# A change to a kernel

A Trainium2 kernel in Tile. Each change is traced through the code before it is run; then its result is given, and at the end why.

## The inputs

From the reference program:

~~~python
D_MODEL = 1024
BATCH = 1
SEQ = 512
DEPTH = 2
N_META = 16
HEAD_DIM = 64
D_MIX = D_MODEL
GROUP_W = D_MIX // 4
N_HEADS = GROUP_W // HEAD_DIM
D_FF = 4 * D_MODEL
RET_CHUNK = 64
GLA_CHUNK = 16
ROPE_BASE = 10000.0
RWKV_DECAY_RANK = 64
RWKV_A_RANK = 64
RWKV_V_RANK = 32
RWKV_G_RANK = 160
S5_CH = 16
S5_GROUPS = GROUP_W // S5_CH
S5_STATE = 64
NORM_EPS = 1e-6
RWKV_LN_EPS = 64e-5
RET_COLS = 4 * GROUP_W
HGRN_COLS = 4 * GROUP_W
RWKV_SPLITS = (GROUP_W, GROUP_W, GROUP_W, RWKV_DECAY_RANK, RWKV_A_RANK, RWKV_G_RANK)
RWKV_COLS = sum(RWKV_SPLITS)
S5_COLS = GROUP_W
N_IN = RET_COLS + HGRN_COLS + RWKV_COLS + S5_COLS
kernel_name = 'hybrid_parallel_heads_ret_hgrn2_rwkv7_s5'
_first_inputs = setup_inputs
_narrow_inputs = setup_inputs
~~~

The reference program's inputs, by name, type and shape:

~~~text
x: float32 [1, 512, 1024]
meta_tokens: float32 [16, 1024]
norm_mix_g: float32 [2, 1024]
w_in: float32 [2, 1024, 3360]
hgrn_lb_logits: float32 [2, 256]
hgrn_norm_g: float32 [2, 64]
rwkv_mu: float32 [2, 1056]
rwkv_w0: float32 [2, 256]
rwkv_w_up: float32 [2, 64, 256]
rwkv_a0: float32 [2, 256]
rwkv_a_up: float32 [2, 64, 256]
rwkv_g_up: float32 [2, 160, 256]
rwkv_k_k: float32 [2, 256]
rwkv_k_a: float32 [2, 256]
rwkv_r_k: float32 [2, 4, 64]
rwkv_ln_w: float32 [2, 256]
rwkv_ln_b: float32 [2, 256]
rwkv_v0: float32 [1, 256]
rwkv_v_down: float32 [1, 256, 32]
rwkv_v_up: float32 [1, 32, 256]
s5_a_re: float32 [2, 16, 64]
s5_a_im: float32 [2, 16, 64]
s5_log_dt: float32 [2, 16]
s5_b_re: float32 [2, 16, 64, 16]
s5_b_im: float32 [2, 16, 64, 16]
s5_c_re: float32 [2, 16, 16, 64]
s5_c_im: float32 [2, 16, 16, 64]
s5_d: float32 [2, 256]
s5_glu_w: float32 [2, 256, 256]
s5_glu_b: float32 [2, 256]
w_out: float32 [2, 1024, 1024]
norm_ffn_g: float32 [2, 1024]
w_ffn_up: float32 [2, 1024, 4096]
w_ffn_down: float32 [2, 4096, 1024]
norm_f_g: float32 [1024]
~~~

## The kernel

This version passes the check below. Parts that the changes do not touch are left out, as marked.

~~~python
import math, contextlib, numpy as np
import concourse.bass as bass
import concourse.tile as tile
from concourse import mybir
F32=mybir.dt.float32; F32R=mybir.dt.float32r; U8=mybir.dt.uint8; I32=mybir.dt.int32
AF=mybir.ActivationFunctionType; ALU=mybir.AluOpType
T=528; NM=16; PADT=48; TP=576
def consts():
    c={}
    c['ident']=np.eye(128,dtype=np.float32)
    c['onesb']=np.kron(np.eye(2),np.ones((64,64))).astype(np.float32)
    s=np.arange(64)
    rho=(s[:,None]<=s[None,:]); al=(s[:,None]<s[None,:])
    c['gmask']=np.tile(np.concatenate([rho,al],1),(2,1)).astype(np.float32)
    m1=(s[:,None]//32==s[None,:]//32)&(s[:,None]%32<16)&(s[None,:]%32>=16)
    c['m1']=np.tile(m1,(2,1)).astype(np.float32)
    rows=np.arange(12)
    c['dmask']=np.repeat((rows[:,None]//4==np.arange(3)[None,:]),64,1).astype(np.float32)
    f=np.arange(128); w=np.arange(64)
    c['hmask']=np.stack([(f[:,None]//(2*m)==w[None,:]//m)&((f[:,None]//m)%2==0) for m in (1,2,4,8,16,32)],1).astype(np.float32)
    c['causal']=(f[:,None]<=f[None,:]).astype(np.float32)
    half=32
# ... lines 23 to 29 left out
    c['cs']=np.stack([cs,sn],1).astype(f32)
    g=np.ones((128,3,8)); e=np.ones((128,3,8))
    for si,(t0,C,L) in enumerate(LSEGS):
        for u in range(2*C):
            for h in range(2):
                p=-(t0+L*(u%C)+np.arange(L)+1.0)*lg[2*(u//C)+h]
                g[:L,si,2*u+h]=np.exp(p); e[:L,si,2*u+h]=64e-6*np.exp(2*p)
    c['gtab']=g.astype(f32); c['etab']=e.astype(f32)
    c['ind']=np.stack([((rows[:,None]%4)//2==a)&(rows[:,None]%2==f[None,:]//64) for a in range(2)],1).astype(np.float32)
    return c
SEGS=((0,3),(3,6),(6,9))
C05=float(np.float32(math.exp(-0.5)))
class Env:
    pass
import heapq, collections
STEP=1; WARM=6500.0; LEAST=3200.0; SWITCH=.092; KEEP=1.5; WCOLS=256; WCOST=.112; WSAFE=.4; FLB=2; NPRE=3; TURNS=10; NPS=[3,3,1,1]
class _Engine:
    def __init__(s,eng,name,sched): s.eng=eng; s.name=name; s.sched=sched
    def __getattr__(s,op):
        f=getattr(s.eng,op)
        def g(*a,**k): s.sched.record(s.name,op,f,a,k)
        return g
class _Op:
    __slots__=("e","op","f","a","k","deps","pre","cost","succ","ready","cols","nbytes","chain","label","pri","order","mode","at")
TICK=10.24/3
def _box(x):
    sh=x.tensor.shape; st=[1]*len(sh)
    for i in range(len(sh)-2,-1,-1): st[i]=st[i+1]*sh[i+1]
    o=x.offset; dims=[(s,n) for s,n in x.ap if n>1 and s]
    hi=o+sum(s*(n-1) for s,n in dims)
    lo=[]; r=o
    for s in st: lo.append(r//s); r%=s
    up=list(lo)
    for s,n in dims:
        d=next((i for i in range(len(st)) if s%st[i]==0 and sh[i]>1),None)
        if d is None or up[d]+s//st[d]*(n-1)>=sh[d]: return (o,hi,None)
        up[d]+=s//st[d]*(n-1)
    return (o,hi,tuple(zip(lo,up)))
def _meet(a,b):
    if a[0]>b[1] or b[0]>a[1]: return False
    if a[2] is None or b[2] is None: return True
    return all(p<=w and v<=q for (p,q),(v,w) in zip(a[2],b[2]))
def _within(a,b):
    if a==b: return True
    if a[2] is None or b[2] is None: return False
    return all(v<=p and q<=w for (p,q),(v,w) in zip(a[2],b[2]))
class Sched:
    def __init__(s,tc):
        s.tc=tc; nc=s.nc=tc.nc
        s.clk={n:.57 for n in ("tensor","vector","scalar","gpsimd","sync")}; s.queue=(.57,0.0); s.recent=[]; s.tiling=(None,None); s.bank={}; s.tag={}; s.idle=None
        s.prev={}; s.tags={}; s.psum=set(); s.done={}; s.label=''; s.pri=None; s.after=set()
        s.start()
        for n in s.clk: setattr(s,n,_Engine(getattr(nc,n),n,s))
    def __getattr__(s,n): return getattr(s.nc,n)
    def start(s): s.ops=[]; s.wr={}; s.rd={}; s.users={}; s.first={}
    def tile(s,pool,pn,shape,dt,name,tag,bufs,psum=False):
        x=pool.tile(shape,dt,name=name,tag=tag,bufs=bufs)
        n=x.tensor.name
        if psum: s.psum.add(n); s.bank[n]=x; s.tag[n]=tag
        s.tags.setdefault((pn,tag),(bufs,[]))[1].append(n)
        return x
    def record(s,e,op,f,a,k):
        o=_Op(); o.e=e; o.op=op; o.mode=o.at=None; o.f=f; o.a=a; o.k=k; o.succ=[]; o.cols=o.nbytes=0; o.ready=0.0; o.chain=None; o.label=s.label; o.pri=s.pri
        if s.pri is not None: s.pri+=1
        out=k["out"] if "out" in k else a[0]
        ins=[x for x in list(a)+list(k.values()) if hasattr(x,"tensor") and x is not out]
        n=1
        for d in out.shape[1:]: n*=d
        price(o,out,ins,n)
        i=len(s.ops); deps=set()
        if op=="matmul":
            t=(out.tensor.name,out.offset)
            if k.get("start"): s.first[t]=i
            else: o.chain=s.first.get(t)
        if op=="matmul" and not k.get("start") or op=="copy_predicated": ins.append(out)
        for x,w in [(y,0) for y in ins]+[(out,1)]:
            t=x.tensor.name
            b=(0,1<<40,((0,1<<40),)) if t in s.psum else _box(x)
            W=s.wr.setdefault(t,[]); R=s.rd.setdefault(t,[])
            for c,j in W:
                if j!=i and _meet(b,c): deps.add(j)
            if w:
                for c,j in R:
                    if j!=i and _meet(b,c): deps.add(j)
                s.wr[t]=[(c,j) for c,j in W if not _within(c,b)]+[(b,i)]
                s.rd[t]=[(c,j) for c,j in R if j==i or not _within(c,b)]
            else: R.append((b,i))
            u=s.users.setdefault(t,[])
            if not u or u[-1]!=i: u.append(i)
            o.ready=max(o.ready,s.done.get(t,0.0))
        o.deps=deps; o.order=s.after-deps; s.ops.append(o)
    def run(s,key,back=False):
        ops=s.ops; N=len(ops)
        clk={e:0.0 for e in s.clk} if back else dict(s.clk); hw,dma=(0.0,0.0) if back else s.queue; mode,place=s.tiling; recent=collections.deque(s.recent); act=sum(x for _,x in recent); idle=[0]*N
        ready={e:[] for e in clk}; late={e:[] for e in clk}
        left=[len(o.succ if back else o.pre) for o in ops]; at=[0.0 if back else o.ready for o in ops]; T=[0.0]*N; Z=[0.0]*N
        push=heapq.heappush; pop=heapq.heappop
        for i,o in enumerate(ops):
            if not left[i]: push(late[o.e],(at[i],i))
        for _ in ops:
            t=1e18
            for x in clk:
                p=late[x]; r=ready[x]
                while p and p[0][0]<=clk[x]:
                    i=pop(p)[1]; push(r,(key[i],i))
                u=clk[x] if r else p[0][0] if p else 1e18
                if u<t: t=u; e=x
            p=late[e]; r=ready[e]
            while p and p[0][0]<=t:
                i=pop(p)[1]; push(r,(key[i],i))
            if e!="tensor" or back: i=pop(r)[1]; o=ops[i]; c=o.cost
            else:
                x=r[0]
                if ops[x[1]].mode!=mode:
                    y=min((y for y in r if y[0]<x[0]+KEEP and ops[y[1]].mode==mode),default=None)
                    if y is not None: x=y
                if x is r[0]: pop(r)
                else: r.remove(x); heapq.heapify(r)
                i=x[1]; o=ops[i]; c=o.cost
                if s.idle is not None:
                    p=clk[e]; n=0
                    while n<32:
                        while recent and recent[0][0]<p-TICK: act-=recent.popleft()[1]
                        if p+WCOST<=t:
                            if act<WARM: recent.append((p,WCOLS)); act+=WCOLS; n+=1
                            p+=WCOST
                            continue
                        while recent and recent[0][0]<t-TICK: act-=recent.popleft()[1]
                        if act>=LEAST: break
                        recent.append((t,WCOLS)); act+=WCOLS; n+=1; t+=WCOST; p=t
                    idle[i]=n
                    if n: mode=(128,128)
                if o.mode!=mode: c+=SWITCH
                elif o.at is not None and o.at!=place: c=c/2+.006
                mode=o.mode; place=o.at
                recent.append((t,o.cols)); act+=o.cols
            T[i]=t
            if o.nbytes:
                clk[e]=t+.06
                if back: hw=max(hw,t)+max(o.cost,o.nbytes/360e3); z=hw+.65
                else: hw=max(hw,t)+o.cost; z=dma=max(dma,hw+(.784 if e=="scalar" else .65))+o.nbytes/360e3
            else:
                z=clk[e]=t+c
            Z[i]=z
            for j,l in (o.pre if back else o.succ):
                if z+l>at[j]: at[j]=z+l
                left[j]-=1
                if not left[j]: push(late[ops[j].e],(at[j],j))
        return T,Z,(clk,(hw,dma),(mode,place),list(recent),idle)
    def flush(s,turns=0):
        ops=s.ops
        last={}
        for (pn,tag),(bufs,names) in s.tags.items(): last.setdefault(pn,[]).extend(names[-bufs:])
        for (pn,tag),(bufs,names) in s.tags.items():
            for q,t in enumerate(names):
                if t not in s.users: continue
                if q>=bufs: before=[names[q-bufs]]
                else: before=last.get(pn-1,[]) if isinstance(pn,int) else []
                mine=set(s.users[t]); old=set(i for x in before for i in s.users.get(x,[])); at=max([s.done.get(x,0.0) for x in before],default=0.0)
                for i in s.users[t]:
                    if not ops[i].deps&mine: ops[i].deps|=old; ops[i].ready=max(ops[i].ready,at)
        for o in ops: o.pre=[(j,lat(ops[j],o)) for j in o.deps]+[(j,-1e9) for j in o.order]
        for i,o in enumerate(ops):
            for j,l in o.pre: ops[j].succ.append((i,l))
        chain=lambda x: [o.pri-1e9 if o.pri is not None else x[i if o.chain is None else o.chain] for i,o in enumerate(ops)]
        best=None; key=list(range(len(ops)))
        def attempt(key,n):
            nonlocal best
            for it in range(n):
                if it: key=chain([-z for z in s.run([-z for z in Z],True)[1]])
                T,Z,state=s.run(key); m=max(Z)
                if best is None or m<max(best[1]): best=T,Z,state
        attempt(key,1)
        if turns:
            best=None; attempt(chain([-z for z in s.run([-z for z in s.run(key)[1]],True)[1]]),turns)
        T,Z,(s.clk,s.queue,s.tiling,s.recent,idle)=best
        for t in s.users: s.done[t]=max(Z[i] for i in s.users[t])
        for k,i in s.keep_warm(T,idle):
            if k is None: o=ops[i]; e=o.e; x=o.f(*o.a,**o.k)
            else: e="tensor"; x=s.nc.tensor.matmul(s.bank[k][:,:WCOLS],s.idle[:,:128],s.idle[:,:WCOLS],start=True,stop=True)
            if e in s.prev: s.tc.add_manual_dep(x.ins,s.prev[e].ins.name,mybir.DependencyInfo(mybir.DependencyClass.NoSync,mybir.DependencyReason.DATA),reason="order")
            s.prev[e]=x
        s.start()
    def keep_warm(s,T,idle):
        ops=s.ops; order=sorted((t,i) for i,t in enumerate(T))
        first={}
        for t,i in order:
            o=ops[i]
            if o.e=="tensor":
                n=(o.k["out"] if "out" in o.k else o.a[0]).tensor.name
                if n not in first: first[n]=t
        free={}
        for (pn,tag),(bufs,names) in s.tags.items():
            if names[0] not in s.psum: continue
            for q,n in enumerate(names):
                if n in first:
                    old=names[q-bufs] if q>=bufs else None
                    free[n]=0.0 if old is None else s.done.get(old,0.0)
        by={}
        for n in free: by.setdefault(s.tag[n],[]).append((first[n],n))
        for x in by.values(): x.sort()
        out=[]; at=dict.fromkeys(by,0)
        for t,i in order:
            if idle[i]:
                for g,x in by.items():
                    while at[g]<len(x) and x[at[g]][0]<t: at[g]+=1
                f,n=min(((free[x[at[g]][1]],x[at[g]][1]) for g,x in by.items() if at[g]<len(x)),default=(1e9,None))
                p=t-WCOST*idle[i]
                for _ in range(idle[i]):
                    if f+WSAFE<=p: out.append((n,i))
                    p+=WCOST
            out.append((None,i))
        return out
AFTER={"vector":.07,"scalar":.05,"tensor":.165,"gpsimd":.0}
WAIT={"vector":.034,"scalar":.035,"tensor":.054,"gpsimd":.079,"sync":.02}
def lat(p,c):
    if p.nbytes: return .92
    if p.e=="tensor" and c.e=="tensor": return 0.0
    return AFTER[p.e]+(.104 if p.e==c.e=="vector" else .092 if p.e==c.e=="scalar" else WAIT[c.e])
def price(o,out,ins,n):
    e=o.e; op=o.op; d=lambda x: math.prod(x.shape[1:])
    if op=="dma_start":
        flat=all(all(p[0]==q[0]*q[1] for p,q in zip(x.ap[1:],x.ap[2:])) for x in (out,ins[0]))
        o.nbytes=4*n*out.shape[0]; o.cost=.457 if flat or out.shape[0]<64 and out.space!=ins[0].space else .63; return
    if e=="tensor":
        up=lambda x: 32 if x<=32 else 64 if x<=64 else 128
        start=lambda x: x.offset//math.prod(x.tensor.shape[1:])
        K=ins[0].shape[0]; M=out.shape[0]; o.mode=(up(K),up(M)); o.at=(start(ins[0]),start(out)) if min(o.mode)<128 else None
        w=.0045+M/1200.0
        if op=="transpose": o.cols=n*K/128.0; o.cost=w
        elif ins[0].dtype==F32R: o.cols=n*K/128.0; o.cost=max(w,n/2250.0+.004)
        else: o.cols=2*n*K/128.0; o.cost=max(2*w,n/600.0+.003)
        return
    ps=any(str(x.space).endswith(bass.MemoryType.PSUM) for x in ins)
    n=max([n]+[d(x) for x in ins])
    if e=="vector":
        if op=="tensor_tensor_scan": o.cost=.06+n*.00213
        elif op=="copy_predicated": o.cost=.06+n*.00143
        elif op=="reciprocal": o.cost=.11+n*.0063
        elif op in ("tensor_scalar","tensor_copy"): o.cost=.115+n*(.00104 if ps else .0006)
        else: o.cost=.135+n*.00103 if ps else .1+n*.00112
    elif e=="scalar": o.cost=.14+n*.00084+.06*(len(ins)>1)
    elif op=="memset": o.cost=.06+n*.00083
    elif o.k.get("op")==ALU.pow: o.cost=.19+.2035*n
    elif op=="tensor_copy": o.cost=.4+n*.00065
    else: o.cost=.37+n*(.00157 if o.k.get("op")==ALU.subtract else .00205)
def c4(x):
    return x.rearrange("p a (c t) -> p a c t",t=64)
def fl2(x):
    return x.rearrange("p u t -> p (u t)")
def fl(x):
    return x.rearrange("p a c t -> p a (c t)")
def head_rsqrt(E,tag,sq,k,nm,mx,t,u):
# ... lines 283 to 285 left out
    for c in range(k):
        for a in range(2):
            nc.tensor.matmul(p[:,c,a],sq[:,a,64*c:64*c+64],E.onesb[:,0::64],start=True,stop=True)
    nc.vector.tensor_scalar(out=t,in0=p.rearrange("p c a h -> p (c a h)"),scalar1=mx,scalar2=None,op0=ALU.max)
    nc.gpsimd.tensor_tensor(out=t,in0=t,in1=E.mhalf[0:64,0:4*k],op=ALU.pow)
    yield
# ... lines 292 to 296 left out
    for a in range(2):
        q=E.ps([128,64*k],f"hq{a}"+nm,tag)
        nc.tensor.matmul(q,E.ind[:4*k,a],u.rearrange("p c t -> p (c t)"),start=True,stop=True)
        r.append(q)
    return r
def tm_norm(E,po,P,eps,nm,center,tg,scale=1.0/64):
# ... lines 303 to 319 left out
def back(E,tag,xs,pt,n,nm):
    t=E.ps([128,n],f"bk{pt}{tag}{nm}",tag)
    for e,P,x in xs:
        E.nc.tensor.transpose(t[:,e:e+P],x[:P,128*pt:128*pt+128],E.ident[:P,:P])
    return t
LSEGS=((0,1,16),(16,2,128),(272,2,128))
def units(x,L):
    return x.rearrange("p a (c t) -> p (a c) t",t=L)
def tmajor(E,tag,src,L,nm):
    U=src.shape[1]
    p=E.ps([L,U,128],"tm"+nm,tag)
    for u in range(U): E.nc.tensor.transpose(p[:,u],src[:,u],E.ident)
    return p
def lin_attn(E,tag,sg,si,AT,Q,K,v,ds,tot,S,scale,eps,tk,tx,ty):
# ... lines 334 to 338 left out
    xf=x.rearrange("p u h d -> p (u h) d")
    if ds is not None:
        nc.gpsimd.tensor_tensor(out=xf,in0=v.rearrange("p u (h d) -> p (u h) d",h=2),in1=ds.unsqueeze(2).to_broadcast([L,2*U,64]),op=ALU.mult)
    yield
    p=E.ps([128,U,64],"kv"+sg,tag)
    for u in range(U):
        if si==2 and u%2: continue
        for hp in range(2):
            q=slice(64*hp,64*hp+64)
            mm(p[q,u],kt[:,u,q],v[:,u,q],start=True,stop=True)
    pv=p.rearrange("p (a c) d -> p a c d",a=2)
    for hp in range(2):
        q=slice(64*hp,64*hp+64)
        if si==0: nc.scalar.copy(S[q,0,:,hp],pv[q,:,0])
        else:
            for c in range(2 if si==1 else 1):
                if tot is None: TT(out=S[q,i0+c+1,:,hp],in0=S[q,i0+c,:,hp],in1=pv[q,:,c],op=ALU.add)
                else:
                    for a in range(2):
# ... lines 358 to 363 left out
    pf=po.rearrange("p u h d -> p (u h) d")
    if ds is None: nc.scalar.copy(xf,pf)
    else: TT(out=xf,in0=pf,in1=xf,op=ALU.add)
    vv=E.sb([128,2*U],"nv"+sg,"nv"+sg[0],1)[:L]
# ... lines 368 to 376 left out
def gated(E,tag,sg,si,x,g,out):
    nc=E.nc
    t0,C,L=LSEGS[si]; U=2*C
    g_,gz=g
    nc.scalar.activation(g_,gz,AF.Tanh,scale=0.5)
    nc.vector.scalar_tensor_tensor(out=g_,in0=g_,scalar=1.0,in1=gz,op0=ALU.add,op1=ALU.mult)
    p=E.ps([128,2,C*L],"bk"+sg,tag)
    for u in range(U): nc.tensor.transpose(p[:,u//C,L*(u%C):L*(u%C)+L],x[:,u].rearrange("p h d -> p (h d)"),E.ident[:L,:L])
    for a in range(2): out(a,t0,C*L,p[:,a],g_[:,a])
    yield
def states(E,tag,sg,S,k):
    if S is None:
        S=E.sb([128,k+1,2,64],f"S{sg}",tag)
        E.nc.gpsimd.memset(S[:,0],0.0)
    else: E.nc.scalar.copy(S[:,0],S[:,k])
    return S
def hgrn(E,load,par,out,layer,tag="hg"):
    nc=E.nc
    TT=nc.vector.tensor_tensor; STT=nc.vector.scalar_tensor_tensor; TS=nc.vector.tensor_scalar; ACT=nc.scalar.activation
    mm=nc.tensor.matmul
    S=E.sb([128,4,2,2,64],f"Sh{layer}","Sh"); nc.gpsimd.memset(S,0.0)
    A={}; Bd={}
# ... lines 399 to 401 left out
    for si,(t0,C,L) in enumerate(LSEGS):
# ... lines 403 to 406 left out
        Q=load("q",si,"h0"); f_=load("f",si,"h1"); v=load("i",si,"h2")
# ... lines 408 to 414 left out
        F=f_
# ... lines 416 to 418 left out
        QK=st("QK","h4")
        nc.gpsimd.tensor_tensor(out=QK,in0=Q,in1=K,op=ALU.mult)
        TT(out=Q,in0=Q,in1=F,op=ALU.mult)
        AT=A[L]; B=Bd[L]
# ... lines 423 to 425 left out
        def bd(m):
            for hp in range(2):
                q=slice(64*hp,64*hp+64)
                nc.scalar.copy(B[q,:,hp].rearrange("p u (b t) -> p u b t",t=m),Qu.rearrange("p u (b z t) -> p u b z t",z=2,t=m)[q,:,:,1])
# ... lines 430 to 432 left out
        while m<L:
            half=m==64; R=64 if half else L; nb=L//(2*m)
            if li: bd(m); yield
            P=E.ps([R,2*U,L//2],f"lv{m}{sg}",tag)
# ... lines 437 to 442 left out
            N=2*n//(2*m)
# ... lines 444 to 457 left out
        def fin(si=si,sg=sg,x=x,n=n):
            yield
            g=(E.sb([128,2,n],"g"+sg,"h1"),load("g",si,"h3"))
            yield from gated(E,tag,sg,si,x,g,lambda a,t0,w,o,g: out(a,t0,w,o,par['ng'],g))
        if si==0: first=fin()
        else:
            if si==1: yield from first
            yield from fin()
def ret(E,load,cs,out,layer,tag="mx"):
    nc=E.nc
    TT=nc.vector.tensor_tensor; STT=nc.vector.scalar_tensor_tensor; ACT=nc.scalar.activation
    mm=nc.tensor.matmul
    S=E.sb([128,4,2,2,64],f"Sr{layer}","s6"); nc.gpsimd.memset(S,0.0)
    for si,(t0,C,L) in enumerate(LSEGS):
# ... lines 472 to 478 left out
        for nm,ta,tb_ in (("q","s1","s2"),("k","s3","s10")):
            qk.append((load(nm,si,ta),load(nm+"s",si,tb_)))
        yield
        vt=E.sb([128,U,128],"tv"+sg,"s8")[:L]
# ... lines 483 to 487 left out
        Q,K=units(qk[0][0],L),units(qk[1][0],L)
        AT=E.sb([L,U,2,L],"AT"+sg,"s5")
        yield
        for u in range(U):
            P=[E.ps([L,L],f"rs{hp}{u}{sg}",tag) for hp in range(2)]
# ... lines 493 to 500 left out
def rwkv(E,load,par,wts,out,layer,vfirst,tag="rw"):
    nc=E.nc
    TT=nc.vector.tensor_tensor; STT=nc.vector.scalar_tensor_tensor; TS=nc.vector.tensor_scalar; ACT=nc.scalar.activation
    mm=nc.tensor.matmul; V=nc.vector
    c3=lambda x:x.rearrange("p a (c t) -> p (a c) t",t=64)
    def dims(i):
        c0,c1=SEGS[i]
        k=c1-c0; sg=f"L{layer}c{c0}"
        def st(shape,nm,tg=None,bufs=1): return E.sb(shape,f"{nm}_{sg}",tg or "R"+nm,bufs)
        return c0,k,64*k,64*c0,sg,4*k,2*k,st
    at=dict(early=0,rest=0,main=0,fin=0); X_={}; Y_={}
    def early():
        for sn in range(len(SEGS)):
# ... lines 514 to 537 left out
            W=st([128,2*k,65],"W")
# ... lines 539 to 549 left out
    def main():
        Zs=None
        for sn in range(len(SEGS)):
# ... lines 553 to 559 left out
            wl=st([128,2*k,1],"wl"); nc.gpsimd.tensor_copy(wl,W[:,:,64:65])
            for hp,q in enumerate(ha):
                STT(out=rv[q,:,1+hp,:],in0=c3(kk)[q],scalar=-1.0,in1=W[q,:,0:64],op0=ALU.mult,op1=ALU.mult)
                TT(out=bv[q,:,hp,:],in0=c3(aa)[q],in1=Wi[q],op=ALU.mult)
            TT(out=rav[:,:,:,0,:],in0=c4(r),in1=W[:,:,1:65].rearrange("p (a c) t -> p a c t",a=2),op=ALU.mult)
            TT(out=kx,in0=kx,in1=g_,op=ALU.mult)
            for hp,q in enumerate(ha): TT(out=bv[q,:,1-hp,:],in0=c3(kx)[q],in1=Wi[q],op=ALU.mult)
            yield
            Gm=st([128,k,4,128],"Gm")
            Gh=Gm.rearrange("p c (a h) t -> p c a h t",h=2)
            Gf=Gm.rearrange("p c h t -> p (c h) t")
            for pt in range(2):
                G=[E.ps([128,k,128],f"G{hp}{pt}{sg}",tag) for hp in range(2)]
# ... lines 573 to 578 left out
            sa=E.scr[layer][c0//3]; sd=E.sd
            for hp,q in enumerate(ha): nc.sync.dma_start(sa[:,hp::2],Gf[q,hp::2,64:128])
            X=st([4*nb,16,16],"X")
            for b in range(4):
# ... lines 583 to 588 left out
            if layer>0:
# ... lines 590 to 604 left out
                TT(out=zv,in0=vf,in1=zv,op=ALU.add)
            for hp,q in enumerate(ha): nc.scalar.copy(rv[q,:,2-hp,:],c3(zv)[q])
            bo=st([128,2,n],"bo")
            for p in range(2):
# ... lines 609 to 657 left out
            A1=st([128,H,64],"A1"); X1=st([128,H,64],"X1"); E2=st([128,H,64],"E2")
            for hp,q in enumerate(ha):
                TT(out=A1[q],in0=Gf[q,hp::2,64:128],in1=E.m1[q].unsqueeze(1).to_broadcast([64,H,64]),op=ALU.mult)
            yield
            Uu=st([128,H,64],"Uu","Rbkp"); Tat=st([128,H,64],"Tat")
            def each(nm,w,x,y):
                px=E.ps([128,H,w],nm+sg,tag)
                for j in range(nb): mm(px[ha[j%2],j//2],x(ha[j%2],j),y(ha[j%2],j//2),start=True,stop=True)
                return px
            nc.scalar.copy(X1,each("px",64,lambda q,j: A1[q,j//2],lambda q,j: Dm[q,j]))
            yield
            DX=st([128,H,32],"DX","Ru"); lo=[slice(64*hp,64*hp+32) for hp in range(2)]; hi=[slice(64*hp+32,64*hp+64) for hp in range(2)]
# ... lines 670 to 687 left out
            for c in range(k):
                S=E.ps([128,2,64],f"S{c}{sg}",tag)
                for pt in range(2):
                    for q in ha: mm(S[q,pt],Tat[q,2*c+pt],Zs[q,c,pt],start=True,stop=True)
                for hp,q in enumerate(ha): TT(out=tav[q,c,:,64*hp:64*hp+64],in0=S[q],in1=Uu[q,2*c:2*c+2],op=ALU.add)
                yield
                zp=E.ps([128,2,64],f"zp{c}{sg}",tag)
# ... lines 695 to 708 left out
                if r0 or c==k-1:
                    P=r0+64
                    xs.append((64*(c+1)-P,P,tm_norm(E,[x[:P] for x in po],P,64e-5,f"rw{c}{sg}",True,tag)))
                yield
            Y_[sn]=(xs,bo); at["main"]=sn+1
    def fin():
        for sn in range(len(SEGS)):
            nc.label=f'rf{sn}'
            c0,k,n,o0,sg,nb,H,st=dims(sn)
# ... lines 718 to 736 left out
def dve_exp(nc,out,x,w):
    V=nc.vector
    k,r,ki=w
    V.tensor_scalar(out=r,in0=x,scalar1=-87.0,scalar2=88.0,op0=ALU.max,op1=ALU.min)
    V.tensor_scalar(out=k,in0=r,scalar1=LOG2E,scalar2=12582912.0,op0=ALU.mult,op1=ALU.add)
    V.tensor_scalar(out=k,in0=k,scalar1=12582912.0,scalar2=None,op0=ALU.subtract)
# ... lines 743 to 751 left out
def dve_sincos(nc,s,c,x,w):
    V=nc.vector
# ... lines 754 to 756 left out
    P=2*math.pi
# ... lines 758 to 775 left out
def cmul(V,or_,oi,ar,ai,br,bi,t):
    V[0].tensor_tensor(out=or_,in0=ar,in1=br,op=ALU.mult)
    V[0].tensor_tensor(out=t[0],in0=ai,in1=bi,op=ALU.mult)
    V[1].tensor_tensor(out=oi,in0=ar,in1=bi,op=ALU.mult)
    V[1].tensor_tensor(out=t[1],in0=ai,in1=br,op=ALU.mult)
    V[0].tensor_tensor(out=or_,in0=or_,in1=t[0],op=ALU.subtract)
    V[1].tensor_tensor(out=oi,in0=oi,in1=t[1],op=ALU.add)
NCH=132
def s5_small(E,sb,lre,lim,ldt):
    nc=E.nc; V=nc.vector
    def st(nm,dt=F32): return sb([128,16],"s5"+nm,"s5"+nm,1,dt)
    TT=lambda o,a,b,op: V.tensor_tensor(out=o,in0=a,in1=b,op=op)
# ... lines 788 to 803 left out
    for j in range(9):
        c2,s2=(ph,mag) if j==0 else (st(f"c2{j}"),st(f"s2{j}"))
        V.scalar_tensor_tensor(out=s2,in0=s,scalar=2.0,in1=c,op0=ALU.mult,op1=ALU.mult)
        TT(c2,c,c,ALU.mult); TT(t0,s,s,ALU.mult); TT(c2,c2,t0,ALU.subtract)
        us.append((c2,s2)); c,s=c2,s2
    return dict(a=(ar,ai),z=(zr,zi),m4=m4,u4=us[2:])
HG=4
MATS=(("CT",[128,2,4,2,64],"s5"),("WN",[128,2,4,2,64],"s6"),("M1",[128,4,2,64],"s7"),("P",[128,2,4,132],"s8"))
def s5_mats(E,sb,sm,bc,l,hf,tag="mx"):
# ... lines 813 to 815 left out
    def st(nm,sh,tg): return sb(sh,nm+sg,tg)
    sh=[128,HG,16]
    tm_=st("tm",[128,2,HG,16],"s0"); t=(tm_[:,0],tm_[:,1])
    W=[st("Wr",[128,HG,7,16],"s1"),st("Wi",[128,HG,7,16],"s2")]
    for x in W: G.memset(x[:,:,4:],0.0)
    br,bi,cr,ci=[bc[:,i,bs] for i in range(4)]
    B=lambda x: x[:,sl].unsqueeze(2).to_broadcast(sh)
# ... lines 823 to 832 left out
    C=[st("Cr",[128,HG,4,16],"s3"),st("Ci",[128,HG,4,16],"s10")]
# ... lines 834 to 838 left out
    CT=st("CT",[128,2,HG,2,64],"s5"); WN=st("WN",[128,2,HG,2,64],"s6"); M1=st("M1",[128,HG,2,64],"s7")
# ... lines 840 to 858 left out
    H=st("H",[64,HG,2,16],"s11"); nc.scalar.copy(H.rearrange("p g a c -> p g (a c)"),p)
# ... lines 860 to 864 left out
    P=st("P",[128,2,HG,NCH],"s8")
    G.memset(P[:,0,:,0:1],1.0); G.memset(P[:,1,:,0:1],0.0)
    tb=st("tb",[128,2,HG,64],"s11")
    b=1; j=0
    while b<NCH:
        w=min(b,NCH-b)
        u=[x[:,sl].unsqueeze(2).to_broadcast([128,HG,w]) for x in sm['u4'][j]]
        cmul(M_,P[:,0,:,b:b+w],P[:,1,:,b:b+w],P[:,0,:,:w],P[:,1,:,:w],u[0],u[1],[tb[:,0,:,:w],tb[:,1,:,:w]])
# ... lines 873 to 875 left out
def s5(E,sm,bc,par,wts,out,l,mats=None,tag="mx"):
    nc=E.nc; V=nc.vector; mm=nc.tensor.matmul; ACT=nc.scalar.activation; G=nc.gpsimd
    TT=V.tensor_tensor; STT=V.scalar_tensor_tensor
    du=E.s5d[l]
    for hf in range(2):
        sg=f"s{l}{hf}"; nc.label=f"s5{hf}"
        sl=slice(8*l+HG*hf,8*l+HG*hf+HG); bs=slice(HG*hf,HG*hf+HG)
        def st(nm,sh,tg): return E.sb(sh,nm+sg,tg)
        if mats is None: CT,WN,M1,P=yield from s5_mats(E,E.sb,sm,bc,l,hf)
        else:
            CT,WN,M1,P=[st(nm,sh,tg) for nm,sh,tg in MATS]
            for x,y in zip((CT,WN,M1,P),mats[hf]): nc.sync.dma_start(x,y)
        yield
        U=st("U",[128,HG,NCH],"s10")
# ... lines 890 to 893 left out
        M=lambda x,gt: x[:,gt].rearrange("p a c -> p (a c)")
        I=[st("Ir",[128,HG,NCH],"s11"),st("Ii",[128,HG,NCH],"s12")]
# ... lines 896 to 902 left out
        J=[st("Jr",[128,HG,NCH],"s1"),st("Ji",[128,HG,NCH],"s2")]; t=st("tt",[128,HG,NCH],"s3")
# ... lines 904 to 910 left out
        Y=I
# ... lines 912 to 914 left out
        X=[st("Xr",[128,HG,NCH+1],"s1"),st("Xi",[128,HG,NCH+1],"s2")]
# ... lines 916 to 958 left out
D=1024; KT=8; FF=4096
_PCOLS={}
def _layout():
    off=0
    for l in range(2):
        for nm,w in (("nmg",8),("nfg",8),("mu",9),("w0",2),("a0",2),("k_k",2),("k_a",2),("r_k",2),("ln_w",2),("ln_b",2),("v0",2),("lbl",2),("ng",1),("d",2),("glub",2)):
            _PCOLS[nm,l]=(off,w); off+=w
    _PCOLS["fg",0]=(off,8); off+=8
    return off
NPAR=_layout()
def _pack_params(I,np):
    P=np.zeros((128,NPAR),np.float32)
    cols=lambda v:v.reshape(-1,128).T
    def put(nm,l,a):
        o,w=_PCOLS[nm,l]; P[:a.shape[0],o:o+a.shape[1]]=a
    for l in range(2):
# ... lines 975 to 981 left out
        put("ng",l,np.tile(I['hgrn_norm_g'][l],2).reshape(128,1))
    put("fg",0,cols(I['norm_f_g']))
    return P
_CC={}
def _pack_consts(np):
    c=consts(); off=0; parts=[]
    for nm in c:
        if nm=="cs": continue
        a=c[nm]; w=int(np.prod(a.shape[1:]))
        _CC[nm]=(off,a.shape); off+=w
        b=np.zeros((128,w),np.float32); b[:a.shape[0]]=a.reshape(a.shape[0],w)
        parts.append(b)
    return np.ascontiguousarray(np.concatenate(parts,1))
def _inputs(I,np):
    I={k:np.asarray(v) for k,v in I.items()}
    A={}
# ... lines 998 to 1022 left out
    A['s5b']=bc.reshape(128,4,2,128).transpose(2,0,1,3).reshape(2,128,512)
    return {k:np.ascontiguousarray(v) for k,v in A.items()}
PROJ="wa k r v s hq hf hi g0 g1 rq rk rv hg rg".split()
WORD=[[[int(z) for z in x] for x in y.split()] for y in "6 02 4,6 02 4".split(",")]
FIRST=3
def _tiles():
    at=dict(wa=2816,k=2304,v=2560,r=2048,g0=2944,s=3104,hq=1024,hf=1280,hi=1536,hg=1792,rq=0,rk=256,rv=512,rg=768)
    return [at[n]+128*i for n in PROJ if n!="g1" for i in range(1 if n in ("wa","g0") else 2)]
HALF=((0,272),(272,528))
RWP=dict(wa=(6,1,128),k=(2,2,128),v=(4,2,128),r=(0,2,128),g0=(7,1,128),g1=(8,1,32))
def build(tc,A,o_ap):
    nc=Sched(tc)
    V=nc.vector; ACT=nc.scalar.activation; mm=nc.tensor.matmul
    TT=V.tensor_tensor; STT=V.scalar_tensor_tensor; TS=V.tensor_scalar
    E=Env(); E.nc=nc
    with tc.tile_pool(name="kp",bufs=1) as kp, tc.tile_pool(name="ps",bufs=1,space=bass.MemoryType.PSUM) as pp:
        np_=[0]; nps=dict(zip(("hv","rw","hg","mx"),NPS))
        def ps(shape,nm,tag):
            t=nc.tile(pp,'ps',[128,512],F32,nm,tag,nps[tag],True)
            n=1
            for s in shape[1:]: n*=s
            v=t[:shape[0],:n]
            if len(shape)==3: v=v.rearrange("p (a b) -> p a b",a=shape[1])
            if len(shape)==4: v=v.rearrange("p (a b c) -> p a b c",a=shape[1],b=shape[2])
            return v
        E.ps=ps
        def keep(shape,nm,tag=None,bufs=1,dt=F32): return nc.tile(kp,'kp',shape,dt,nm,tag or nm,bufs)
        def pooled(pool):
            np_[0]+=1; q=np_[0]; return lambda shape,nm,tag,bufs=1,dt=F32: nc.tile(pool,q,shape,dt,nm,tag,bufs)
        class Weights:
            def __init__(s,jobs,n):
                s.p=[(src[:,4*i:4*i+4],m) for src,m in jobs for i in range(src.shape[1]//4)]
                s.at_={}; s.raw={}; s.hl={}; s.at=0; s.n=0
                for j in range(n): s.load(j)
            def load(s,j):
                if j<len(s.p):
                    src,m=s.p[j]
                    s.at_[j]=len(nc.ops); s.raw[j]=keep([128,4,m],f"wr{j}","wraw",3)
                    nc.sync.dma_start(s.raw[j],src)
            def ahead(s):
                j=s.n; s.n+=1
                if j<len(s.p):
                    m=s.p[j][1]; raw=s.raw.pop(j)
                    if j<len(s.p)-8: hi=keep([128,4,m],f"wh{j}","whi",3,F32R); lo=keep([128,4,m],f"wl{j}","wlo",3,F32R)
                    else: hi,lo=[x[:,:4*m].rearrange("p (a m) -> p a m",a=4) for x in pair(f"w{j}","x")]
                    ACT(hi,raw,AF.Copy)
                    V.tensor_tensor(out=lo,in0=raw,in1=hi.bitcast(F32),op=ALU.subtract)
                    s.hl[j]=(hi,lo)
                    if j: s.load(j+2)
            def take(s,n=2):
                while s.n<s.at+3: s.ahead()
                j=s.at; s.at+=n
                return j
        def heavy(w,xs,n0,n1,nm,m=128,order=range(8),step=STEP,last=False):
            q=ps([m,n1-n0],"p"+nm,"hv")
            order=list(order)
            for i,k in enumerate(order):
                if w+i//4>=WS.n: WS.ahead()
                xh,xl=xs[k]; hi,lo=WS.hl[w+k//4]; j=k%4
                mm(q,hi[:,j],xh[:,n0:n1],start=i==0,stop=False)
                mm(q,hi[:,j],xl[:,n0:n1],start=False,stop=False)
                mm(q,lo[:,j],xh[:,n0:n1],start=False,stop=i==len(order)-1)
                if last and i%4==3: WS.hl.pop(w+i//4); WS.ahead()
                if step and i%step==step-1: yield
            return q
        def part(w,i,xs,ks,n0,n1,nm,last):
            q=ps([128,n1-n0],"p"+nm,"hv")
            for j,k0 in enumerate(ks):
                hi,lo=WS.hl[w+j]
                for k in range(2):
                    xh,xl=xs[k0+k]; c=2*k+i
                    mm(q,hi[:,c],xh[:,n0:n1],start=j+k==0,stop=False)
                    mm(q,hi[:,c],xl[:,n0:n1],start=False,stop=False)
                    mm(q,lo[:,c],xh[:,n0:n1],start=False,stop=j+1==len(ks) and k==1)
                    if last and k==1: WS.hl.pop(w+j); WS.ahead()
            return q
        def together(*g):
            g=[[x,None,''] for x in g]
            while g:
                for x in list(g):
                    while x[1] is None or x[1]():
                        nc.label=x[2]
                        try: x[1]=next(x[0])
                        except StopIteration: g.remove(x); break
                        x[2]=nc.label
        def now(g):
            while True:
                try: next(g)
                except StopIteration as e: return e.value
        def split(src,hi,lo,scale=None,eng=None):
            if scale is None:
                ACT(hi,src,AF.Copy)
                (eng or V).tensor_tensor(out=lo,in0=src,in1=hi.bitcast(F32),op=ALU.subtract)
            else:
                ACT(hi,src,AF.Copy,scale=scale)
                STT(out=lo,in0=src,scalar=scale,in1=hi.bitcast(F32),op0=ALU.mult,op1=ALU.subtract)
        def pair(nm,tag,pool=None):
            return tuple(nc.tile(pool or kp,'p'+tag,[128,T],F32R,f"x{s}{nm}",tag+s,8) for s in "hl")
        class Stat:
            def __init__(s,nm,sb,t0=0,t1=T):
                s.nm=nm; s.acc=None; s.sb=sb; s.n=0; s.t0=t0; s.w=t1-t0
                s.bs=88 if s.w==T else 128; s.nb=s.w//s.bs; s.tg="" if s.w>256 else str(t0)
            def add(s,x):
                q=s.sb([128,s.w],f"sq{s.nm}",f"sq{s.tg}",2); s.n+=1
                if s.nm=="n0" and s.n%2==0: nc.gpsimd.tensor_tensor(out=q,in0=x,in1=x,op=ALU.mult)
                else: ACT(q,x,AF.Square)
                if s.acc is None: s.acc=q
                else:
                    a=s.sb([128,s.w],f"sa{s.nm}",f"sa{s.tg}",2)
                    TT(out=a,in0=s.acc,in1=q,op=ALU.add); s.acc=a
# ... lines 1133 to 1150 left out
        def pc(nm,l):
            o,w=_PCOLS[nm,l]; return par[:,o:o+w]
# ... lines 1153 to 1155 left out
        E.scr=[[nc.dram_tensor(f"sa{l}{i}",[64,12,64],F32,kind="Internal").ap() for i in range(3)] for l in range(2)]
        E.sd=nc.dram_tensor("sd",[2,12,64,64],F32,kind="Internal").ap()
        E.s5d=[[nc.dram_tensor(f"s5d{l}{i}",[256,4,NCH],F32,kind="Internal").ap() for i in range(2)] for l in range(2)]
        E.zd=[]
        for l in range(2):
            d={}
            for nm,m,w in [("wa",128,1),("k",128,2),("v",128,2),("r",128,2),("g0",128,1),("g1",32,1)]+[("h"+c,128,2) for c in "qfig"]+[("r"+c,128,2) for c in ("q","k","v","g","qs","ks")]:
                d[nm]=nc.dram_tensor(f"zd{nm}{l}",[m,w,T],F32,kind="Internal").ap()
# ... lines 1164 to 1172 left out
        hD=nc.dram_tensor("hD",[D,T],F32,kind="Internal").ap()
        X=[]
        with tc.tile_pool(name="ip",bufs=1) as ip:
# ... lines 1176 to 1196 left out
        def drv(nm,l,src,a,b):
            o,w=_PCOLS[src,l]
            t=keep([128,w],f"{nm}{l}"); TS(out=t,in0=par[:,o:o+w],scalar1=a,scalar2=b,op0=ALU.mult,op1=ALU.add)
            return t
# ... lines 1201 to 1228 left out
        for l in range(2):
            O=[None]*KT
            with contextlib.ExitStack() as es:
                mps=contextlib.ExitStack()
                mp=mps.enter_context(tc.tile_pool(name=f"mp{l}",bufs=1))
# ... lines 1234 to 1238 left out
                def zs(w,nm):
                    zn[0]+=1
                    return early([128,w],nm,f"hh{zn[0]%2}")
                def proj(dst,m=128,perm=False):
                    w=WS.take()
                    for (n0,n1) in HALF:
                        p=yield from heavy(w,X,n0,n1,f"i{l}_{w}_{m}_{n0}",m,last=n0>0)
                        if perm:
                            TT(out=dst[:,:,n0//4:n1//4],in0=p.rearrange("p (n s) -> p s n",s=4),in1=rstd[:m,n0:n1].rearrange("p (n s) -> p s n",s=4),op=ALU.mult)
                        else:
                            if l==0 and w<2*NPRE: nc.scalar.copy(dst[:,n0:n1],p); p=dst[:,n0:n1]
                            V.tensor_tensor(out=dst[:,n0:n1],in0=p,in1=rstd[:m,n0:n1],op=ALU.mult)
# ... lines 1251 to 1253 left out
                def shifted(nm,a,mi,m=128):
                    t=zs(1+T,f"zs{l}{mi}")
                    nc.gpsimd.memset(t[:m,0:1],0.0)
                    yield from proj(t[:m,1:],m)
                    d=early([128,T],f"zl{l}{mi}","hh2")
                    ACT(d[:m],t[:m,:T],AF.Copy,scale=rp[l]['mu'][:m,mi:mi+1])
                    STT(out=d[:m],in0=t[:m,1:],scalar=rp[l]['omu'][:m,mi:mi+1],in1=d[:m],op0=ALU.mult,op1=ALU.add)
                    nc.sync.dma_start(zd[nm][:,a],d[:m])
                def loader(zd_,pre):
                    def load(nm,c0,tg,two=1,m=128):
                        k=3; n=64*k; o0=64*c0
                        t=sb([m,2,k,64] if two else [m,n],f"{pre}{nm}{l}c{c0}",tg)
                        v=fl(t) if two else t
                        lead=max(PADT-o0,0)
                        if lead: nc.gpsimd.memset(v[:,:,:lead] if two else v[:,:lead],0.0)
                        src=zd_[nm][:,:,o0+lead-PADT:o0+n-PADT]
                        nc.sync.dma_start(v[:,:,lead:] if two else v[:,lead:],src if two else src[:,0])
                        return t
                    return load
                def lload(pre):
                    def load(nm,si,tg):
                        t0,C,L=LSEGS[si]
                        t=sb([128,2,C*L],f"{pre}{nm}z{l}c{si}",tg)
                        nc.sync.dma_start(t,zd[pre+nm][:,:,t0:t0+C*L])
                        return t
                    return load
                def seg(o0,n):
                    a=max(PADT-o0,0)
                    return a, o0+a-PADT, n-a
                def odst(kt):
                    if O[kt] is None: O[kt]=pair(f"o{l}{kt}","x")
                    return O[kt]
                OF={}; sn=[0]
                EARLY={4:336,5:336,2:272,3:272}
                def stage(kt,t0,w):
                    if t0>=EARLY.get(kt,0):
                        sn[0]+=1
                        return sb([128,256],f"of{l}s{sn[0]}",f"ofr{kt//2}")[:,:w]
                    if kt not in OF: OF[kt]=early([128,T],f"of{l}{kt}",f"hh{kt+2}")
                    return OF[kt][:,t0:t0+w]
                def put(kt,f,t0,w):
                    def do():
                        oh,ol=odst(kt)
                        split(f,oh[:,t0:t0+w],ol[:,t0:t0+w],eng=nc.gpsimd)
                    do()
                def out_rw(pt,o0,n,s2,pg):
                    a,t0,w=seg(o0,n)
                    f=stage(4+pt,t0,w)
                    TT(out=f,in0=s2[:,a:a+w],in1=pg[:,a:a+w],op=ALU.mult)
                    put(4+pt,f,t0,w)
                def mk_out(k0):
                    def out_m(pt,t0,w,o,sc,g):
                        f=stage(k0+pt,t0,w)
                        STT(out=f,in0=o,scalar=sc,in1=g,op0=ALU.mult,op1=ALU.mult)
                        put(k0+pt,f,t0,w)
                    return out_m
                def out_s5(pt,q,y):
                    STT(out=q,in0=q,scalar=1.0,in1=y,op0=ALU.add,op1=ALU.mult)
                    v=q.rearrange("p (t n) -> p t n",t=4)
                    oh,ol=odst(6+pt)
                    oh=oh.rearrange("p (n t) -> p t n",t=4); ol=ol.rearrange("p (n t) -> p t n",t=4)
                    ACT(oh,v,AF.Copy,scale=.25)
                    STT(out=ol,in0=v,scalar=.25,in1=oh.bitcast(F32),op0=ALU.mult,op1=ALU.subtract)
                done=set()
                def g_proj(names):
                    for nm in names:
# ... lines 1320 to 1334 left out
                        done.add(nm)
                def ld(pre): return loader({k[len(pre):]:v for k,v in zd.items() if k.startswith(pre)},pre)
                def s5_all():
                    bc=None
                    if l==0:
                        bc=early([128,4,8,16],f"bc{l}","hh3"); nc.after={WS.at_[14]}; nc.sync.dma_start(bc,A['s5b'][l].rearrange("p (i g c) -> p i g c",i=4,g=8)); nc.after=set()
                    wts['glu']=A['glu'][l]
                    yield from s5(E,E.sm5,bc,sp[l],wts,out_s5,l,E.s5m if l else None)
                    done.add("S5")
# ... lines 1344 to 1359 left out
                def wout(g,each=None):
                    nc.label=f'wo{g[0]}'
                    for u in range(4):
                        w=WS.take(len(g))
                        for i in range(2):
                            m=2*u+i
                            for (n0,n1) in halves:
                                p=part(w,i,O,g,n0,n1,f"o{l}_{g[0]}_{m}_{n0}",last=i==1 and n1==T)
                                TT(out=h[m][:,n0:n1],in0=p,in1=h[m][:,n0:n1],op=ALU.add)
                            if each: each(m)
                for g in WORD[l][:-1]: wout(g)
                mps.close()
                fp=es.enter_context(tc.tile_pool(name=f"fp{l}",bufs=1))
# ... lines 1373 to 1375 left out
                def x2(m):
                    X2.append(pair(f"f{l}{m}","y",fp))
                    split(h[m][:,t0:],X2[m][0][:,t0:],X2[m][1][:,t0:],scale=pc("nfg",l)[:,m:m+1])
                    st2.add(h[m][:,t0:])
                wout(WORD[l][-1],x2)
                r2=st2.rstd(squared=True)
                def mats1():
                    bc=sb([128,4,8,16],"bc1","bc"); nc.sync.dma_start(bc,A['s5b'][1].rearrange("p (i g c) -> p i g c",i=4,g=8))
                    E.s5m=[]
                    for hf in range(2):
                        ts=yield from s5_mats(E,sb,E.sm5,bc,1,hf)
                        d=[nc.dram_tensor(f"s5m{nm}{hf}",sh,F32,kind="Internal").ap() for nm,sh,tg in MATS]
                        for x,y in zip(d,ts): nc.sync.dma_start(x,y)
                        E.s5m.append(d)
                side=mats1() if l==0 else iter(())
                def final(i):
                    n0,n1=ends[i]
                    rstd=st3[i].rstd(r=sb([128,T],f"rl{i}","rl",2))
                    for k in range(0,KT,2):
                        t_=sb([128,2,n1-n0],f"out{k}{i}","out",4)
                        for j in range(2):
                            STT(out=t_[:,j],in0=h[k+j][:,n0:n1],scalar=pc("fg",0)[:,k+j:k+j+1],in1=rstd[:,n0:n1],op0=ALU.mult,op1=ALU.mult)
                        nc.sync.dma_start(o_ap[128*k:128*k+256,n0-NM:n1-NM].rearrange("(a p) t -> p a t",a=2),t_)
# ... lines 1399 to 1401 left out
                for b in range(4):
# ... lines 1403 to 1417 left out
                    G=[[(m,halves)] for m in range(KT)]
# ... lines 1419 to 1441 left out
                X=Xn
                if l:
                    nc.flush()
def kernel(**inputs):
# ... lines 1446 to 1450 left out
    A=_inputs(inputs,_np)
    nc=_bacc.Bacc("TRN2",target_bir_lowering=False,num_devices=1)
    arrays={}; aps={}
    for n,a in A.items():
        arrays[f"in_{n}"]=a
        aps[n]=nc.dram_tensor(f"in_{n}",a.shape,_mybir.dt.from_np(a.dtype),kind="ExternalInput").ap()
    o=nc.dram_tensor("out_0",(D,T-NM),_mybir.dt.float32,kind="ExternalOutput").ap()
# ... lines 1458 to 1463 left out
~~~

## The check

Each version is built for the chip and then run in the instruction-level simulator with its race detector on. The run must end, and the outputs must be finite and agree with the reference within bounds. A version can fail by a data race, a semaphore race, a deadlock, NaN or inf, wrong values, a read of memory that it has not written, or a refusal by the build. The simulator fills memory that was never written with NaN and refuses most reads of bytes that still belong to an earlier tile. Tile gives a tile its slot at its first write; tiles of one tag take their slots in the order in which the code first writes them, while other ready work may be reordered; a deadlock over slots is found when the kernel is built.

## Change 1, to the kernel above

~~~diff
--- before.py
+++ after.py
@@ -42,7 +42,7 @@
 class Env:
     pass
 import heapq, collections
-STEP=1; WARM=6500.0; LEAST=3200.0; SWITCH=.092; KEEP=1.5; WCOLS=256; WCOST=.112; WSAFE=.4; FLB=2; NPRE=3; TURNS=10; NPS=[3,3,1,1]
+STEP=1; WARM=6500.0; LEAST=3500.0; SWITCH=.1; DRAIN=.05; KEEP=3.0; WCOLS=256; WCOST=.112; WSAFE=.4; FLB=2; NPRE=3; TURNS=10; NPS=[3,3,1,1]
 class _Engine:
     def __init__(s,eng,name,sched): s.eng=eng; s.name=name; s.sched=sched
     def __getattr__(s,op):
@@ -143,24 +143,27 @@
                 if ops[x[1]].mode!=mode:
                     y=min((y for y in r if y[0]<x[0]+KEEP and ops[y[1]].mode==mode),default=None)
                     if y is not None: x=y
+                o=ops[x[1]]
+                if o.at is not None and o.mode==mode and o.at==place:
+                    y=min((y for y in r if y[0]<x[0]+KEEP and ops[y[1]].mode==mode and ops[y[1]].at!=place),default=None)
+                    if y is not None: x=y
                 if x is r[0]: pop(r)
                 else: r.remove(x); heapq.heapify(r)
                 i=x[1]; o=ops[i]; c=o.cost
+                if o.mode!=mode: c+=SWITCH+(DRAIN if place is not None else 0.0)
                 if s.idle is not None:
-                    p=clk[e]; n=0
+                    p=clk[e]; n=0; w=WCOLS*max(o.mode[0],64)/128.0; d=WCOST if o.mode[1]>64 else WCOST/2+.002
                     while n<32:
                         while recent and recent[0][0]<p-TICK: act-=recent.popleft()[1]
-                        if p+WCOST<=t:
-                            if act<WARM: recent.append((p,WCOLS)); act+=WCOLS; n+=1
-                            p+=WCOST
+                        if p+d<=t:
+                            if act<WARM: recent.append((p,w)); act+=w; n+=1
+                            p+=d
                             continue
                         while recent and recent[0][0]<t-TICK: act-=recent.popleft()[1]
                         if act>=LEAST: break
-                        recent.append((t,WCOLS)); act+=WCOLS; n+=1; t+=WCOST; p=t
+                        recent.append((t,w)); act+=w; n+=1; t+=d; p=t
                     idle[i]=n
-                    if n: mode=(128,128)
-                if o.mode!=mode: c+=SWITCH
-                elif o.at is not None and o.at!=place: c=c/2+.006
+                if o.mode==mode and o.at is not None and o.at!=place: c=c/2+.006
                 mode=o.mode; place=o.at
                 recent.append((t,o.cols)); act+=o.cols
             T[i]=t
@@ -206,7 +209,9 @@
         for t in s.users: s.done[t]=max(Z[i] for i in s.users[t])
         for k,i in s.keep_warm(T,idle):
             if k is None: o=ops[i]; e=o.e; x=o.f(*o.a,**o.k)
-            else: e="tensor"; x=s.nc.tensor.matmul(s.bank[k][:,:WCOLS],s.idle[:,:128],s.idle[:,:WCOLS],start=True,stop=True)
+            else:
+                K,M=i[0]; e="tensor"; q=M*(i[1]%(128//M))
+                x=s.nc.tensor.matmul(s.bank[k][q:q+M,:WCOLS],s.idle[:K,:M],s.idle[:K,:WCOLS],start=True,stop=True)
             if e in s.prev: s.tc.add_manual_dep(x.ins,s.prev[e].ins.name,mybir.DependencyInfo(mybir.DependencyClass.NoSync,mybir.DependencyReason.DATA),reason="order")
             s.prev[e]=x
         s.start()
@@ -234,10 +239,10 @@
                 for g,x in by.items():
                     while at[g]<len(x) and x[at[g]][0]<t: at[g]+=1
                 f,n=min(((free[x[at[g]][1]],x[at[g]][1]) for g,x in by.items() if at[g]<len(x)),default=(1e9,None))
-                p=t-WCOST*idle[i]
-                for _ in range(idle[i]):
-                    if f+WSAFE<=p: out.append((n,i))
-                    p+=WCOST
+                m=ops[i].mode; d=WCOST if ops[i].mode[1]>64 else WCOST/2+.002; p=t-d*idle[i]; m=(max(m[0],64),max(m[1],64))
+                for j in range(idle[i]):
+                    if f+WSAFE<=p: out.append((n,(m,j)))
+                    p+=d
             out.append((None,i))
         return out
 AFTER={"vector":.07,"scalar":.05,"tensor":.165,"gpsimd":.0}
~~~

### Trace

1. The hunks in order.
- Constants: `LEAST` 3200 to 3500, `SWITCH` .092 to .1, new `DRAIN=.05`, `KEEP` 1.5 to 3.0. Model numbers only.
- `run`: a second pick among ready tensor ops that prefers the same `mode` with `at!=place`. The switch cost moves up and fillers are priced by `w` and `d`. `if n: mode=(128,128)` goes. This alters `T`, `Z` and `idle`, and so the TensorE order for tags hv, rw, hg, mx.
- `flush`: the filler matmul writes `s.bank[k][q:q+M,:WCOLS]` from `s.idle[:K,:M]` and `s.idle[:K,:WCOLS]`.
- `keep_warm`: filler entries carry `(m,j)` with `m` raised to at least (64,64), spaced by `d`.

2. Names and unpacking. `DRAIN`, `w` and `d` are defined before use. `o.mode` is set by `price` for every tensor op, and `idle[i]` is nonzero only for tensor ops, so `ops[i].mode[1]` exists. `out.append((n,(m,j)))` unpacks in `for k,i in ...` as `K,M=i[0]`, `i[1]=j`. In `run`, `w` and `d` shadow nothing used later. `e="tensor"` is still set for the ordering edge. These lines run.

3. Filler shapes. Real modes map as (32,32) to (64,64), (32,128) to (64,128), (128,64) to itself. For M=64, `128//M`=2 and j=0,1,2,...,31 gives q=0,64,0,...,64. For M=128, q=0. The output is [M,256] fp32, 1 KiB per partition, inside one 2 KiB bank of the [128,512] tile. lhsT [K,M] and rhs [K,256] both start at partition 0, so the row position is 0. The output starts at 0 or 64. The Trainium skill, "TensorE: Matmul & The Clock Gate", allows positions 0/32/64/96, with the column tile taken from the output's start partition. Both reads are sub-ranges of `s.idle[:,:128]` and `s.idle[:,:WCOLS]`, so no new bytes are read. The lines that set `nc.idle` and its dtype are left out, so the legality of a 64-column output at partition 64 for that dtype cannot be read here.

4. Is the reordering itself legal? The new pick takes only entries of `r`, which hold ops with `left==0`. In `record`, a PSUM tile is one whole box, `(0,1<<40,...)`, so every write to one PSUM tile depends on the previous access. Groups such as `heavy` (`start=i==0`, then accumulate) and the run `mm(S[q,pt],...)` keep program order. The `at!=place` preference therefore only interleaves different PSUM tiles, which sit in different banks. Cross-engine waits come from Tile, traced in `T` order, and `T` of a consumer is at least `z+l` of its producer. The data flow of real ops is unchanged.

5. Slot order. In `flush`, the first users of a tile get `deps|=old` for `names[q-bufs]`, so a new order still releases a slot before its reuse. For fillers, the target per tag is `x[at[g]]`, the first tile with `first>=t`, and all earlier tiles of the tag are already written. The filler is emitted only if `f+WSAFE<=p`, where `f` is the finish of the old holder's last user. All those users have `T<p<=t` and are emitted earlier, so the filler's slot wait points backwards on every queue. `p=t-d*idle[i]` uses the same `d` as `run`. A smaller `d` moves `p` closer to `t` and never past it. One doubt remains: with 3 bufs, `first` order among three tiles of hv or rw can differ from allocation order. In that case `free[n]` names `names[q-3]`, but the slots free at that time number at least one, since tile n's own predecessor is done. A tile not yet written finds its slot when its own predecessor finishes, which happens without the filler's tile. No cycle follows.

6. Does a filler spoil data or written-bits? It lands only in a tile with no real write yet (`first>=t`, and the entries come before `(None,i)`). It uses `start=True`, so it overwrites. With q=64 it clears and sets bits in quadrants 2 and 3 only. Every printed first real write uses `start=True` (`heavy`, `part`, `each`, `S`, `kv`, `head_rsqrt`) or is a transpose, and so clears its own quadrants and overwrites. The old filler covered 128 partitions by 256 columns, and the new one may cover half of that. A read that depended on filler bytes is the question. In `lin_attn`, `p[q,u]` is skipped for `si==2 and u%2`, and the read `pv[q,:,c]` runs `range(1)`, c=0, which is u=0 and u=2, both written. In `each`, nb writes cover both halves for `j//2`. The bodies of `zp`, `G`, `lv` are left out.

7. Bank conflict between row tiles. The Trainium skill, "PSUM — Partial Sum Buffer", warns that two TensorE writes from different row tiles of one tiling mode into one bank and quadrant collide. Before the change the filler was a full (128,128) matmul. Now a filler in mode (64,64) comes from row tile 0 and writes quadrants 0-1 or 2-3 of tile n.
- The `min` may choose the tile of op i itself when `first[n]==t`.
- For `S`, the first write is `mm(S[q,pt],...)` with q=ha[0]: row 0, partitions 0-63, the same row tile as the filler. The second write has row 64 and partitions 64-127.
- A filler with odd j wrote partitions 64-127 from row tile 0. With two emitted fillers the queue reads: filler (row 0, col 0), filler (row 0, col 64), real (row 0, col 0), real (row 64, col 64). The second and fourth share bank and quadrants 2-3 from different row tiles.
- Only a NoSync queue edge joins them. The same page states that matmuls start and complete in program order, but row tiles can overlap in time.
- The same holds for `each` (`px[ha[j%2],j//2]`) and `kv`-like tiles where K is 64, and for `G[1]` and `P[1]` if their first matmul reads from partition 64. Those matmul lines are left out. The passing code gives each hp its own tile there, which fits this rule.

8. What lies between those two writes? The intervening real matmul uses row tile 0, the filler's own row group. The row-64 matmul starts after it in program order, so the filler has drained from row tile 0 by then. The direct case needs a filler followed at once by a first real write from row 64 into the same tile. That requires the tile of op i to have the smallest `free` among four tags, with `f+.4<=p`. This depends on the schedule and is not shown by the printed lines.

9. Weighing. No fault is certain on every schedule. Names, shapes, slot order and accumulation flags close in steps 2 to 6. The possible faults, in order met: a build refusal of the 64-column filler for the unseen dtype of `s.idle`, then a row-tile bank conflict from step 7. The riskiest new access is `s.bank[k][q:q+M,:WCOLS]` at q=64. It is closed for data by `if f+WSAFE<=p` together with `first>=t` and `start=True`, and only partly closed for row tiles. The forecast is a pass, with a bank conflict as the main alternative.

Verdict before the run: it passes the check (chance of passing: 57 in 100).

### Result

The version failed with a data race.

~~~text
PsumBankConflict: PSUM bank conflict (core 0): PE WRITE(pakL1c6_9345) and the earlier PE WRITE(pakL1c6_9345) both use PSUM bank 5, partitions 0-31, and nothing orders them: the earlier instruction is PE instruction #9301 and engine PE is only synchronized with PE instructions through #9283. PSUM collision: two Tensor Engine matmuls from different row tiles (stationary operands at SBUF partitions 0 and 64, tiling mode 64x64) write the same PSUM bank quadrant (partitions 0-63 and 0-63) without ordering. The PE array runs different row tiles of one tiling mode concurrently; on trn2 this is NRT error 1004 (PSUM_COLLISION) at 4 or more fp32 columns per matmul and silently wrong sums at 1-2 columns.
Prior Instruction I-15622 :  PE Matmult out=[dt.float32@pakL1c6_9345_set:[[512, 64], [1, 256]]] in=[dt.bfloat16@zero_65_set:[[256, 64], [1, 256]], dt.bfloat16@zero_65_set:[[256, 64], [1, 64]]] start_tensor_calc=True stop_tensor_calc=True tile_size=(64, 64) tile_position=(0, 0) ldweights=False 
Current Instruction I-15623 :  PE Matmult out=[dt.float32@pakL1c6_9345_set:[[512, 64], [1, 64]]] in=[dt.float32@tav_L1c6_9336_set+49152:[[768, 64], [1, 64]], dt.float32@Gm_L1c6_9321_set+98368:[[1536, 64], [1, 64]]] start_tensor_calc=True stop_tensor_calc=True tile_size=(64, 64) tile_position=(64, 0) 
~~~

## Trying a fix

Step 7 of the trace found this kind of fault and step 8 left it open: filler I-15622, at `tile_position=(0, 0)`, and the first real write I-15623, at (64, 0), both write partitions 0-63 of `pakL1c6_9345` in mode 64x64. The changed `s.idle[:K,:M]` always reads row 0. The filler must use the row tile of its target's real writes on those partitions, or be dropped when they differ.

~~~diff
--- before.py
+++ after.py
@@ -211,6 +211,6 @@
             if k is None: o=ops[i]; e=o.e; x=o.f(*o.a,**o.k)
             else:
-                K,M=i[0]; e="tensor"; q=M*(i[1]%(128//M))
-                x=s.nc.tensor.matmul(s.bank[k][q:q+M,:WCOLS],s.idle[:K,:M],s.idle[:K,:WCOLS],start=True,stop=True)
+                (K,M),q,r=i; e="tensor"
+                x=s.nc.tensor.matmul(s.bank[k][q:q+M,:WCOLS],s.idle[r:r+K,:M],s.idle[r:r+K,:WCOLS],start=True,stop=True)
             if e in s.prev: s.tc.add_manual_dep(x.ins,s.prev[e].ins.name,mybir.DependencyInfo(mybir.DependencyClass.NoSync,mybir.DependencyReason.DATA),reason="order")
             s.prev[e]=x
@@ -242,5 +242,10 @@
                 m=ops[i].mode; d=WCOST if ops[i].mode[1]>64 else WCOST/2+.002; p=t-d*idle[i]; m=(max(m[0],64),max(m[1],64))
                 for j in range(idle[i]):
-                    if f+WSAFE<=p: out.append((n,(m,j)))
+                    q=m[1]*(j%(128//m[1])); R=set()
+                    if m[0]<128:
+                        for z in s.users.get(n,()):
+                            y=ops[z]
+                            if y.e=="tensor" and y.mode[0]<128 and y.at[1]<q+m[1] and q<y.at[1]+y.mode[1]: R.add(64*(y.at[0]//64))
+                    if f+WSAFE<=p and len(R)<2: out.append((n,(m,q,max(R,default=0))))
                     p+=d
             out.append((None,i))
~~~

A 64-row filler now shares the row tile of every 64-row real write on its partitions, so no pair in one mode differs in row; where two rows meet, no filler is sent. Tiles such as `S` get row 64 for partitions 64-127. The new risk is reading `s.idle` at partitions 64-127, which the old `s.idle[:,:128]` likely covered already. An unrelated later fault remains possible but less likely than a pass. Chance of passing: 82 in 100.

The patched version passed the check.

The run shows that giving the filler the row tile of its recorded writers, or dropping it, ends the conflict; which of the two happened to the filler of `pakL1c6_9345` is not shown, and the patched version was not run on a chip. The patch cures the fault and keeps the fillers in the next matmul's mode, raised to at least 64 by 64 as in change 1. It gives up the fillers where `len(R)` reaches 2, so idle gaps can stay unfilled there. `s.users` holds only the accesses of the current flush, so a writer in a later flush is not compared. That `s.idle` covers partitions 64-127 was a guess at left-out lines; the run raised no objection to it.

## Why change 1 failed

The rule is in the Trainium skill, "PSUM — Partial Sum Buffer": different row tiles of one tiling mode must not write one bank and quadrant unsynchronised. `keep_warm` copied `ops[i].mode` but not `ops[i].at`, and a NoSync edge is no synchronisation. Before the change, `s.idle[:,:128]` made each filler a full 128x128 matmul, never a second row tile. At these column counts a chip would raise the error on overlap (not run).

The trace in hindsight. Step 8 named the real case, "a filler followed at once by a first real write from row 64 into the same tile", then dropped it as "not shown by the printed lines". It did not weigh how likely that choice was. The printed code favours it: `x[at[g]][0]<t` keeps op i's own tile eligible, `rw` has 3 bufs so its `free` is likely early, the filler takes op i's mode, and the raised `LEAST` tends to add fillers. Step 7 had itself noted separate tiles per hp in `G` and `P`, a sign of row-64 writers. An open hazard should not have become a pass in step 9.

Step 8's "the filler has drained from row tile 0 by then" is no ordering: the message credits only synchronisation. So the filler need not stand directly before the row-64 write, and the four-matmul queue of step 7 was already a conflict. Step 7 worked quadrants 2-3 only, but the collision also arises at q=0. Step 9 repeats the slip when it calls the access at q=64 the riskiest. Step 7 also lists `kv`-like tiles, but in `lin_attn` the K of the `kv` matmuls is L, which `LSEGS` sets to 16 or 128, never 64. The build refusal in step 9 did not occur, and the patched version keeps 64-partition filler outputs.

To carry over. When a change turns a full 128x128 matmul into a tiled one, list every other matmul of that tiling mode that can write the same PSUM bank and quadrants with only queue order between them, and compare row positions; queue order does not separate different row tiles. Where a scheduler picks the target tile, check every tile it may pick.
